# A change to a kernel

A Trainium2 kernel in raw Bass. Each change is traced through the code before it is run; then its result is given, and at the end why.

## The inputs

From the reference program:

~~~python
D_MODEL = 1024
BATCH = 1
SEQ = 256
DEPTH = 1
HEAD_DIM = 64
N_HEADS_MOBA = 8
N_HEADS_SB = 8
W_MOBA = N_HEADS_MOBA * HEAD_DIM
W_SB = N_HEADS_SB * HEAD_DIM
MOBA_BLOCK = 256
MOBA_TOPK = 3
Q_CHUNK = 128
PEER_HEADS = 8
PEER_NKEYS = 128
PEER_N_EXPERTS = PEER_NKEYS * PEER_NKEYS
PEER_QDIM = 256
PEER_HALF = PEER_QDIM // 2
PEER_TOPK = 16
PEER_TOK_CHUNK = 128
RMS_EPS = 1e-6
IN_SPLITS = [W_MOBA, W_MOBA, W_MOBA, W_SB, W_SB, W_SB, D_MODEL, D_MODEL]
IN_WIDTH = sum(IN_SPLITS)
DEPTH_2 = 2
GRID_W = 64
CTX_LEN = 256
N_MIXERS = 3
FFN_HIDDEN = -(-8 * D_MODEL // (3 * 256)) * 256
CONV_WIDTH = 3
MLA_HEADS = D_MODEL // 64
MLA_Q_LORA = 3 * D_MODEL // 4
MLA_KV_LORA = D_MODEL // 4
MLA_NOPE = 64
MLA_ROPE = 32
MLA_V = 64
DIFF_HEADS = 8
DIFF_HEAD_DIM = D_MODEL // (2 * DIFF_HEADS)
ROPE_THETA = 10000.0
NORM_EPS = 1e-6
Q_BLOCK = 128
_drawn_inputs = setup_inputs
def setup_inputs(seed=0):
    out = dict(first_inputs(seed))
    for name, value in second_inputs(seed + 1).items():
        if name != "x":
            out[name + "_2"] = value
    return out
def setup_inputs(seed=0):
    import zlib
    import numpy as np
    out = dict(_drawn_inputs(seed))
    spreads = {}
    factors = {'norm1_g': 3.566,
     'norm2_g': 2.682,
     'final_norm_g': 4.859,
     'ctx_2': 4.269,
     'norm_mix_g_2': 4.061,
     'norm_ffn_g_2': 19.633,
     'conv_b_2': 32.649,
     'mla_q_norm_g_2': 31.418,
     'mla_kv_norm_g_2': 42.054,
     'mla_qn_nope_g_2': 41.968,
     'mla_qn_rope_g_2': 64.0,
     'mla_kn_nope_g_2': 51.268,
     'mla_kn_rope_g_2': 52.587}
    for name, (base, spread) in spreads.items():
        noise = np.random.default_rng([zlib.crc32(name.encode()), seed]).standard_normal(out[name].shape)
        drawn = base * np.exp(spread * noise) if base else spread * noise
        out[name] = jnp.asarray(drawn.astype(out[name].dtype))
    for name, factor in factors.items():
        out[name] = (out[name] * factor).astype(out[name].dtype)
    return out
~~~

## The kernel

This version passes the check below. Parts that the changes do not touch are left out, as marked.

~~~python
from contextlib import ExitStack
import numpy as np
import concourse.bass as bass
from concourse import mybir
P = 128
T = 256
D = 1024
KD = D // P
HID = 2816
KH = HID // P
HEADS = 8
DH = 64
# ... lines 13 to 50 left out
for _s in range(1, FIRST):
    EARLY += [("qkv", _s)] + mod_turns(_s - 1)
for _s in range(HALVES + 3):
    EARLY += mod_turns(beat_mods(_s)[0])
    if _s in BEAT:
        EARLY.append(chunk_name(BEAT[_s]))
    EARLY += mod_turns(beat_mods(_s)[1])
    if _s >= 4 and _s % 2 == 0:
        EARLY.append(("pair", (_s - 4) // 2))
    if 2 <= _s < HALVES + 2:
        EARLY.append(("turn", _s - 2))
LAST_MODS = [[43], [44], [45], [46, 47]]
OUTS = []
for _n, _s in enumerate((("out_moba", 0), ("out_moba", 2), ("out_sb", 0), ("out_sb", 2))):
    OUTS += [_s, (_s[0], _s[1] + 1)]
    for _j in LAST_MODS[_n]:
        OUTS += mod_turns(_j)
OUTS.append(("mod_turn", MOD_QUADS - 1))
MLAG = 2
MATT = []
for _s in range(MH + MLAG + 1):
    if _s >= MLAG + 2 and _s % 2 == 0:
        MATT.append(("pair", (_s - MLAG - 2) // 2))
    if 0 <= _s - MLAG < MH:
        MATT += [("turn", 2 * (_s - MLAG)), ("turn", 2 * (_s - MLAG) + 1)]
KV_FIRST = 6
QUADS = MH // 4
KVQ = ([("kv", _n) for _n in range(2 * KV_FIRST)] + [("q", _n) for _n in range(2 * QUADS)]
       + [("kv", _n) for _n in range(2 * KV_FIRST, MH)])
KV_CHUNKS = [(0, range(0, 4)), (1, range(4, 6)), (10, range(6, 8))]
SIDE = ["kv_ones", "kpe_mean", "kpe_turn", "q_ones"] + [("key_mean", _n) for _n in range(KV_FIRST)]
for _n in range(QUADS):
    SIDE += [("rope_turn", _n - 1)] if _n else []
    SIDE += [("nope_mean", _n), ("rope_mean", _n)]
SIDE += [("key_mean", _n) for _n in range(KV_FIRST, MH // 2)] + [("rope_turn", QUADS - 1)]
ROOTS = [_x for _x in SIDE if "turn" not in _x[0] and _x != "kpe_turn"]
UP_FIRST = 8
def layer0(s, first):
    ups = [(f"up_{s}", 22, 22)] if s == "lat" else [("up_ctx", 24, UP_FIRST), ("turn_p", 0, 2), ("up_rest", 0, 22 - UP_FIRST)]
    outs = [("conv_out_ctx", 4, 4)] if s == "ctx" else [("conv_outs", 0, len(CONV_OUTS)), ("conv_out_lat", 4, 0)]
    return first + outs + [(f"ffnnorm_{s}", 0, 1)] + ups + [(f"down_{s}", 11, 4)]
PEER = []
for _s in range(8):
    PEER.append(("peer_q", _s))
    if _s == 1:
        PEER += [("turn_x2", _g) for _g in range(2)]
    if _s >= 3 and _s % 2 == 1:
        PEER.append(("peer_scores", _s // 2 - 1))
PEER += [("peer_scores", _g) for _g in range(3, 8)]
MIXES = [("turn_ctx", _g) for _g in range(4)] + [("mix", 0), ("mixnorm_ctx", 0), ("mix", 1), ("mix", 2), ("mix", 3)]
CONV_OUTS = [("conv_out_lat", 0), ("mixnorm1_ctx", 0)] + [("conv_out_lat", _s) for _s in range(1, 4)]
NORMS = ["norm1", "mixnorm_ctx", "norm2", "ffnnorm_ctx", "mixnorm_lat", "mixnorm1_ctx", "ffnnorm_lat", "ffnnorm1"]
SUMS = ["mixnorm_ctx", "ffnnorm_ctx", "mixnorm1_ctx"]
STREAMS = ["norm1", "norm2", "ffnnorm_lat", "mixnorm1_lat", "ffnnorm1"]
STAGES = ([("turn_x", 0, 4), ("vectors", 0, 2), ("norm1", 0, 1), ("early", 0, len(EARLY)), ("qkv", 12, 0),
           ("gates", 8, 0), ("outs", 0, len(OUTS)), ("out_moba", 2, 0), ("out_sb", 2, 0), ("mixes", 0, len(MIXES)), ("mix", 4, 0),
           ("norm2", 0, 1), ("turn_keys", 0, 4),
           ("peer", 0, len(PEER)), ("peer_q", 8, 0)]
          + layer0("ctx", [("conv_in_ctx", 12, 12)])
          + layer0("lat", [("mixnorm_lat", 0, 1), ("conv_in_lat", 12, 12)])
          + [("mixnorm1_lat", 0, 1), ("mla_in", 5, 6),
             ("heads", 11, 0), ("kvq", 0, len(KVQ)),
             ("mla_attention", 0, len(MATT)), ("mla_out", 4, 4), ("ffnnorm1", 0, 1), ("up_1", 22, 22),
             ("down_1", 11, 4), ("turn_out", 0, 4)])
CHUNK = firsts([(n, c) for n, c, _ in STAGES])
GROUP = firsts([(n, g) for n, _, g in STAGES])
PLACE = {x: GROUP["early"] + n for n, x in enumerate(EARLY)} | {x: GROUP["outs"] + n for n, x in enumerate(OUTS)} | {x: GROUP["peer"] + n for n, x in enumerate(PEER)}
PLACE |= {x: GROUP["kvq"] + n for n, x in enumerate(KVQ)}
PLACE |= {x: GROUP["mixes"] + n for n, x in enumerate(MIXES)} | {x: GROUP["conv_outs"] + n for n, x in enumerate(CONV_OUTS)}
PLACE |= {("up_ctx", s): GROUP["up_rest"] + s - UP_FIRST for s in range(UP_FIRST, 22)}
def group(stage, s):
    return PLACE[stage, s] if (stage, s) in PLACE else GROUP[stage] + s
RUNS = [("qkv", 20), ("mix", 4), ("peer_q", 8), ("conv_in_lat", 12), ("up_lat", 33), ("up_1", 33)]
NORM_RUNS = ["qkv", "peer_q", "conv_in_lat", "up_lat", "up_1"]
RUN_OF = {"qkv": ("qkv", 0), "gates": ("qkv", 12), "mix": ("mix", 0), "peer_q": ("peer_q", 0), "conv_in_lat": ("conv_in_lat", 0), "up_lat": ("up_lat", 0), "down_lat": ("up_lat", 22),
          "up_1": ("up_1", 0), "down_1": ("up_1", 22)}
SPLIT_BEFORE = {}
_count = [0] * SLOTS
for _run, _n in RUNS:
    SPLIT_BEFORE[_run] = list(_count)
    for _j in range(_n):
        _count[(CHUNK[_run] + _j) % SLOTS] += 1
SLOTS_P = 256
# ... lines 134 to 148 stand in the diff
LOW_AT = [248, 252]
UP_COLS = [D, D, HID - 2 * D]
def deep_out(kind, s):
    if kind == "conv_in":
        return 4 * (s // 4), D
    if kind == "conv_out":
        return 0, D
    cols = UP_COLS[s // 8]
# ... lines 157 to 162 stand in the diff
    return [(kind, s) for kind, s, at in CTX_AT if at == n]
SCORED = [6, 5, 5, 0]
SEEN = [slice(0, P), slice(P, P + T)]
PACK = P + T
VROWS = firsts([("norm1", 8), ("norm2", 8), ("final", 8), ("mix", 16), ("ffn", 16), ("conv_k", 24),
                ("conv_b", 8), ("q_lat", 6), ("kv_lat", 2), ("c", 8), ("c_ctx", 8), ("qn", 1), ("qr", 1), ("kn", 1), ("kr", 1),
                ("end", 0)])
CCOLS = firsts([("ident", 128), ("ones", 256), ("mean", 128), ("mean_rope", 128), ("turn", 128), ("cos", T), ("sin", T),
                ("iota", 16), ("row", 4), ("eps", 1), ("eps2", 1), ("end", 0),
                ("dist", P + T), ("strict", P + T), ("all", 0)])
def constants():
    c = np.zeros((P, CCOLS["all"]), np.float32)
    def put(name, a):
        c[:a.shape[0], CCOLS[name]:CCOLS[name] + a.shape[1]] = a
    put("ident", np.eye(P))
    put("ones", np.ones((P, 256)))
    put("mean", np.kron(np.eye(2), np.full((NOPE, NOPE), 1.0 / NOPE)))
    put("mean_rope", np.kron(np.eye(4), np.full((ROPE, ROPE), 1.0 / ROPE)))
    axis, half = ROPE // 2, ROPE // 4
    turn = np.zeros((ROPE, ROPE))
    for a in range(2):
        for j in range(half):
            lo = a * axis + j
            turn[lo, lo + half] = -1.0
            turn[lo + half, lo] = 1.0
    put("turn", np.kron(np.eye(4), turn.T))
    inv = np.float32(10000.0) ** (-np.arange(0, axis, 2, dtype=np.float32) / np.float32(axis))
    t = np.arange(T)
    ang = np.concatenate([(t // 64).astype(np.float32)[:, None] * inv] * 2
                         + [(t % 64).astype(np.float32)[:, None] * inv] * 2, axis=1)
    put("cos", np.tile(np.cos(ang).T, (4, 1)))
    put("sin", np.tile(np.sin(ang).T, (4, 1)))
    for tile in range(2):
        s = np.arange(P * (tile + 1))[None, :]
        q = (tile * P + np.arange(P))[:, None]
        put_at = SEEN[tile].start
        c[:, CCOLS["dist"] + put_at:CCOLS["dist"] + put_at + s.size] = np.where(s <= q, q - s, BIG)
        c[:, CCOLS["strict"] + put_at:CCOLS["strict"] + put_at + s.size] = np.where(s < q, 0.0, -BIG)
    c[:, CCOLS["iota"]:CCOLS["iota"] + 16] = np.arange(16)
    r = np.arange(P)[:, None]
    put("row", np.concatenate([(r % 64 == 32 * half + np.arange(2)[None, :]) for half in range(2)], axis=1).astype(np.float32))
    c[:, CCOLS["eps"]] = EPS
    c[:, CCOLS["eps2"]] = EPS * EPS
    return c
def program(nc, w, consts_dram, out_dram):
    with ExitStack() as ctx:
        def sb(name, shape, dt=F32):
            return ctx.enter_context(nc.sbuf_tensor(name, shape, dt))
        def sem(name):
            return ctx.enter_context(nc.semaphore(name))
        bank = [ctx.enter_context(nc.psum_tensor(f"bank{b}", [P, 512], F32)) for b in range(BANKS)]
        wide = [ctx.enter_context(nc.psum_tensor(f"wide{b}", [P, 1024], F32)) for b in range(2)]
        sbank = [wide[b // 2][:, 512 * (b % 2):512 * (b % 2) + 512] for b in range(4)]
        ring, ring_at = [], []
        for s in range(SLOTS):
            ring.append(sb(f"weights{s}", [P, SLOT]))
            ring_at.append(nc.sbuf_base - 4 * SLOT)
        consts = sb("consts", [P, CCOLS["end"]])
        vec = sb("vec", [P, VROWS["end"]])
        cvec = sb("cvec", [P, KD, 32])
        modb = sb("modb", [P, 96])
        mod = sb("mod", [P, 2, 48, 2])
        gmod = sb("gmod", [P, 2, 2, KD, 2])
        h_lat = sb("h_lat", [P, KD, T])
        h_ctx = sb("h_ctx", [P, KD, T])
        nrm = sb("nrm", [P, 2 * KD * T])
        sq = sb("sq", [P, KD, T])
        std = sb("std", [P, 2, 2 * T])
        rstd = sb("rstd", [P, 2, 2 * T])
        gfin = sb("gfin", [P, 2, KD])
        small_root = sb("small_root", [P, 1])
        idx = sb("idx", [P, SLOTS_P], U32)
        gates_p = sb("gates_p", [P, SLOTS_P])
        dots = sb("dots", [P, 16])
        gelus = sb("gelus", [P, 16])
        wts = sb("wts", [P, 16])
        top_scratch = sb("top_scratch", [P, 288])
        rows_m = sb("rows_m", [P, D])
        big = sb("big", [P, 10368])
        big_at = nc.sbuf_base - 4 * 10368
        more = sb("more", [P, 18432])
# ... lines 244 to 384 left out
        v_landed = [sem(f"v_landed{j}") for j in range(VBUFS)]
# ... lines 386 to 478 left out
        def _(sp):
# ... lines 480 to 506 left out
                load_deep("down_ctx", w["ffn_w_down_2"][0], 11)
            def load_ffn(up, down, layer):
                gv = w["ffn_w_gate_2"][layer].rearrange("(k p) n -> p k n", p=P)
                uv = w["ffn_w_up_2"][layer].rearrange("(k p) n -> p k n", p=P)
                for j, s, i in steps(sp, 0, 11, 2):
                    load(up, 2 * s, i, gv[:, :, bass.ds(j * WIDE, WIDE)], (KD, WIDE))
                    load(up, 2 * s + 1, i, uv[:, :, bass.ds(j * WIDE, WIDE)], (KD, WIDE))
                load_deep(down, w["ffn_w_down_2"][layer], 11)
            def load_layer0(s, first):
                mv = w["conv_w_in_2"][0].rearrange("(k p) n -> p k n", p=P)
                for c in range(2):
                    load(first, c, 0, mv[:, :, c * WIDE:(c + 1) * WIDE], (KD, WIDE))
                sp.wait_ge(v_landed[(SLOTS_P - 1) % VBUFS], 16 * ((SLOTS_P - 1) // VBUFS + 1))
                for j, c, i in steps(sp, 2, 10):
                    load(first, c, i, mv[:, :, bass.ds(j * WIDE, WIDE)], (KD, WIDE))
                load_wide(f"conv_out_{s}", w["conv_w_out_2"][0], 4)
                load_ffn(f"up_{s}", f"down_{s}", 0)
            for b in range(SLOTS):
                sp.sem_inc(w_free[b], 1)
            sp.dma_start(x_tok, w["x"][0].rearrange("(a p) d -> p a d", p=P)).then_inc(s_tokens, 16)
            sp.dma_start(consts[:, :], consts_dram[:, 0:CCOLS["end"]]).then_inc(s_tokens, 16)
            wi = w["w_in"][0].rearrange("(k p) n -> p k n", p=P)
            for s in range(SLOTS):
                load("qkv", s, 0, wi[:, :, s * WIDE:(s + 1) * WIDE], (KD, WIDE))
            for s in range(SLOTS, 12):
                if s == 6:
                    sp.dma_start(masks, consts_dram[:, CCOLS["end"]:CCOLS["all"]]).then_inc(s_masks, 16)
                load("qkv", s, 0, wi[:, :, s * WIDE:(s + 1) * WIDE], (KD, WIDE))
            load_wide("gates", w["w_in"][0], 8, first=12 * WIDE)
            for stage, key in (("out_moba", "w_out_moba"), ("out_sb", "w_out_sb")):
                mv = w[key][0].rearrange("(k p) n -> p k n", p=P)
                for s in range(2):
                    load(stage, s, 0, mv[:, :, s * 512:(s + 1) * 512], (4, 512))
            wait_emptied(sp, "pair", HALVES // 2 - 1)
            sp.dma_start(ctx_tok, w["ctx_2"][0].rearrange("(a p) d -> p a d", p=P)).then_inc(s_context, 16)
            load_wide("mix", w["w_mix_out"][0], 4)
            sp.dma_start(keys, w["peer_sub_keys"][0].rearrange("h b n c -> n (h b) c")).then_inc(s_keys, 16)
            load_wide("peer_q", w["peer_w_q"][0], 8)
            load_context()
            load_layer0("lat", "conv_in_lat")
            mv = w["mla_w_in_2"][0].rearrange("(k p) n -> p k n", p=P)
            load("mla_in", 0, 0, mv[:, :, QLAT:QLAT + KVLAT], (KD, KVLAT))
            load("mla_in", 1, 0, mv[:, :, QLAT + KVLAT:QLAT + KVLAT + ROPE], (KD, ROPE))
            for s in range(3):
                load("mla_in", 2 + s, 0, mv[:, :, WIDE * s:WIDE * s + WIDE], (KD, WIDE))
            mv = w["mla_w_kv_up_2"][0].rearrange("(k p) n -> p k n", p=P)
            kvv = mv
            for s, pairs in KV_CHUNKS[0:2]:
                load("heads", s, 0, mv[:, :, 256 * pairs[0]:256 * pairs[-1] + 256], (2, 256 * len(pairs)))
            mv = w["mla_w_q_up_2"][0].rearrange("(k p) n -> p k n", p=P)
            for s in range(8):
                load("heads", 2 + s, 0, mv[:, :, 2 * QH * s:2 * QH * (s + 1)], (6, 2 * QH))
            s, pairs = KV_CHUNKS[2]
            load("heads", s, 0, kvv[:, :, 256 * pairs[0]:256 * pairs[-1] + 256], (2, 256 * len(pairs)))
            load_wide("mla_out", w["mla_w_out_2"][0], 4)
            load_ffn("up_1", "down_1", 1)
            wait_all_emptied(sp, "turn_out", 4)
            sp.dma_start(out_dram[0].rearrange("(a p) d -> p a d", p=P), out_tok).then_inc(s_out, 16)
            sp.wait_ge(s_out, 16)
        N_VECTORS = 16 * 24
        @block.gpsimd
        def _(pool):
            for j in range(2 * MODS):
                if j == 1:
                    pool.wait_ge(s_sq_free, 1)
                if j >= 3:
                    pool.wait_ge(s_mod_used, j - 2)
                quad, part = j // MOD_PARTS, j % MOD_PARTS
                mv = w["mod_w_2"][j // MODS].rearrange("(k p) n -> p k n", p=P)
                at = D * (quad % (MOD_QUADS // 2))
                nc.gpsimd.dma_start(mod_w[j % 3], mv[:, 2 * part:2 * part + 2, at:at + D]).then_inc(m_landed[j % 3], 16)
            def fetch(table, n, dst, landed):
                at = bass.IndirectOffsetOnAxis(ap=idx[:, n:n + 1], axis=0)
                nc.gpsimd.indirect_dma_start(out=dst, out_offset=None, in_=w[table][0], in_offset=at)\
                    .then_inc(landed, 16)
            def fetch_u(n):
                if n % TOPK == 0:
                    pool.wait_ge(s_group, n // TOPK + 1)
                if n >= UBUFS:
                    pool.wait_ge(s_dot, n - UBUFS + 1)
                fetch("peer_u", n, ubuf[n % UBUFS], u_landed[n % UBUFS])
            def fetch_v(n):
                if n >= VBUFS:
                    if by_vector(n):
                        pool.wait_ge(s_vadd, rows_by(by_vector, n - VBUFS + 1))
                    else:
                        pool.wait_ge(s_vdone, rows_by(by_tensor, n - VBUFS + 1))
                fetch("peer_v", n, vbuf[n % VBUFS], v_landed[n % VBUFS])
            wait_full(pool, "peer_q", 5)
            for n in range(UBUFS):
                fetch_u(n)
            wait_full(pool, "peer_q", 7)
            for n in range(SLOTS_P):
                fetch_v(n)
                if n + UBUFS < SLOTS_P:
                    fetch_u(n + UBUFS)
            for g in range(4):
                wait_full(pool, "down_lat", g)
            for n in range(4):
                rows = slice((96, 32, 64, 0)[n], (96, 32, 64, 0)[n] + 32)
                nc.gpsimd.memset(q[rows, n::4, :], 0.0).then_inc(s_kcat, 1)
                pool.wait_ge(s_kcat, n + 1)
            pool.wait_ge(s_kpe, 1)
            for half in range(2):
                rows = slice(64 - 64 * half, 128 - 64 * half)
                nc.gpsimd.tensor_copy(kcat[rows, half::2, :], kpe[rows, :].unsqueeze(1).to_broadcast([64, MH // 2, 2 * T]))\
                    .then_inc(s_kcat, 1)
                pool.wait_ge(s_kcat, 5 + half)
        @block.tensor
        def _(pe):
            def product(stage, rhs, kt, i, s, cols=WIDE, width=T, group=None):
                wt = ring[slot_of(stage, s)][:, 0:kt * cols].rearrange("p (k n) -> p k n", k=kt)
                g = s if group is None else group
                wait_weights(pe, stage, s, i)
                wait_free(pe, stage, g, i)
                b = bank[bank_of(stage, g)]
                for m in range(cols // P):
                    for k in range(kt):
                        mm = nc.tensor.matmul(b[:, m * width:(m + 1) * width], wt[:, k, m * P:(m + 1) * P],
                                              rhs(k), start=(k == 0), stop=(k == kt - 1))
                        if m == k == 0:
                            opens(stage, s, mm)
                mm.then_inc(full[bank_of(stage, g)], 1)
            def opens(stage, s, mm):
                if CHUNK[stage] + s > 0:
                    mm.then_inc(w_free[(CHUNK[stage] + s - 1) % SLOTS], 1)
            def products(stage, rhs, n, kt=KD):
                for j, s, i in steps(pe, 0, n):
                    product(stage, rhs, kt, i, s)
            def turns(stage, g, pieces):
                wait_free(pe, stage, g)
                b = bank[bank_of(stage, g)]
                for col, src in pieces:
                    n, m = src.shape[0], src.shape[1]
                    mm = nc.tensor.transpose(b[0:m, col:col + n], src, ident[0:n, 0:n])
                mm.then_inc(full[bank_of(stage, g)], 1)
            def norm(stage):
                pe.wait_ge(s_sq, SUMS.index(stage) + 1)
                wait_free(pe, stage, 0)
                b = bank[bank_of(stage, 0)]
                for k in range(KD):
                    mm = nc.tensor.matmul(b[:, 0:T], ones[:, 0:P], sq[:, k, 0:T], start=(k == 0), stop=(k == KD - 1))
                mm.then_inc(full[bank_of(stage, 0)], 1)
            def norm_stream(stage):
                wait_free(pe, stage, 0)
                b = bank[bank_of(stage, 0)]
                for g in range(4):
                    pe.wait_ge(s_bank_sq, 4 * STREAMS.index(stage) + g + 1)
                    for k in (2 * g, 2 * g + 1):
                        mm = nc.tensor.matmul(b[:, 0:T], ones[:, 0:P], sq[:, k, :], start=(k == 0), stop=(k == KD - 1))
                mm.then_inc(full[bank_of(stage, 0)], 1)
            def three(out, hi, lo, b, cut, start, stop, high=None, **more_args):
                high = w_hi[b] if high is None else high
                first = nc.tensor.matmul(out, cut(high), hi, start=start, stop=False, **more_args)
                nc.tensor.matmul(out, cut(w_lo[b]),
                                 hi, start=False, stop=False, **more_args)
                return first, nc.tensor.matmul(out, cut(high), lo, start=False, stop=stop, **more_args)
            def product_split(stage, i, s, n=None):
                _, _, slot, count = split_of(stage, s)
                pe.wait_ge(w_split[slot], i + count)
                wait_free(pe, stage, s, i)
                b = bank[bank_of(stage, s)]
                for m in range(2):
                    for k in range(KD):
                        if n is not None and m == 0:
                            pe.wait_ge(s_x_lo, KD * n + k + 1)
                        first, mm = three(
# ... lines 674 to 714 left out
            def ffn_split(up, dn, n):
                first_pair(up, n + 3)
                for j, s, i in steps(pe, 1, 10, 2):
                    for half in range(2):
                        product_split(up, i, 2 * s + half)
# ... lines 720 to 876 left out
            for s in range(4):
                product_split("mix", 0, s)
                if s == 0:
                    norm("mixnorm_ctx")
# ... lines 881 to 926 left out
            def ctx_part(kind, s):
                if kind == "conv_in":
                    if s == 0:
                        pe.wait_ge(s_norm, 2)
                    deep_chunk("conv_in", s, con)
                if kind == "conv_out":
                    if s == 0:
                        pe.wait_ge(s_conv, 4)
                    deep_chunk("conv_out", s, lambda n: cproj[:, n, :])
                if kind == "norm":
                    norm("ffnnorm_ctx")
                if kind == "up":
                    if s == 0:
                        pe.wait_ge(s_norm, 4)
                    deep_chunk("up", s, con)
# ... lines 942 to 955 left out
            for n in range(SLOTS_P):
                if n == P:
                    pe.wait_ge(s_ptok, 2)
                if by_tensor(n):
                    pe.wait_ge(s_diag, rows_by(by_tensor, n + 1))
                    pe.wait_ge(v_landed[n % VBUFS], 16 * (n // VBUFS + 1))
                    for c in range(2):
                        mm = nc.tensor.matmul(vo[:, 512 * c:512 * c + 512], diags[n % DIAGS],
                                              vbuf[n % VBUFS][:, 512 * c:512 * c + 512],
# ... lines 965 to 972 left out
                if n % P == P - 1:
                    pe.wait_ge(s_vadd, rows_by(by_vector, n + 1))
# ... lines 975 to 996 left out
            for s in range(4):
                product("conv_out_lat", convolved if s == 0 else lambda k: cproj[:, k, :], KD, 0, s)
                if s == 0:
                    norm("mixnorm1_ctx")
# ... lines 1001 to 1178 left out
        def _(act):
# ... lines 1180 to 1232 left out
            def gated(up, dn, n):
                for j, s, i in steps(act, 0, 11, 2):
                    high(up, 2 * s + 3, i)
                    high(up, 2 * s + 4, i)
                    act.wait_ge(s_hid, j + (11 * n + 1))
                    leave(up, 2 * s, hid_raw[:, s % 2], i, func=ACT.Silu)
# ... lines 1239 to 1352 left out
            def ctx_part(kind, s):
                if kind == "conv_in" and s % 4 == 3:
                    for g in range(s - 3, s + 1):
                        leave("conv_in_ctx", g, cproj[:, 2 * g:2 * g + 2, :])
                if kind == "norm":
                    root("ffnnorm_ctx", D)
                if kind == "up" and s % 8 == 3:
                    first, cols = deep_out("up", s)
# ... lines 1361 to 1364 left out
            for quad in range(SLOTS_P // 4):
# ... lines 1366 to 1371 left out
                for n in range(4 * quad, 4 * quad + 4):
                    if by_vector(n):
# ... lines 1374 to 1500 left out
        def _(v):
# ... lines 1502 to 1562 left out
            def hidden_split(up, dn, n):
                for j, s, i in steps(v, 0, 11, 2):
                    low(up, 2 * s + 3, i)
                    low(up, 2 * s + 4, i)
                    wait_full(v, up, 2 * s + 1, i)
                    wait_emptied(v, up, 2 * s, i)
                    b = bank_of(up, 2 * s + 1)
                    raw = hid_raw[:, s % 2]
                    tt(raw, raw, bank[b][:, :].rearrange("p (a t) -> p a t", a=2), ALU.mult).then_inc(free[b], 1)
                    wait_emptied(v, up, 2 * s + 1, i)
# ... lines 1573 to 1776 left out
            def weigh(quad):
                v.wait_ge(s_gelu, quad + 1)
                lo = 4 * (quad % 4)
                tt(wts[:, lo:lo + 4], gelus[:, lo:lo + 4], gates_p[:, 4 * quad:4 * quad + 4], ALU.mult)\
                    .then_inc(s_wts, 1)
            def add_row(n):
                v.wait_ge(s_wts, n // 4 + 1)
                v.wait_ge(v_landed[n % VBUFS], 16 * (n // VBUFS + 1))
                row = vbuf[n % VBUFS].rearrange("p (k t) -> p k t", k=4)
                wt = wts[:, n % 16:n % 16 + 1]
                if n % P == 1:
                    if n > P:
                        v.wait_ge(s_vsum, 2 * (n // P))
                    done = nc.vector.tensor_scalar(vsum, row, wt, None, ALU.mult)
                else:
                    v.wait_ge(s_vadd, rows_by(by_vector, n))
                    done = nc.vector.scalar_tensor_tensor(vsum, row, wt, vsum, ALU.mult, ALU.add)
                done.then_inc(s_vadd, 1)
            def add_first_tile():
                for g in range(2):
                    wait_full(v, "turn_p", g)
                    b = bank_of("turn_p", g)
                    here = h_lat[:, 4 * g:4 * g + 4, 0:P]
                    tt(here, here, bank[b][:, :].rearrange("p (k n) -> p k n", k=4), ALU.add).then_inc(free[b], 1)
            def add_last_tile():
                for c in range(2):
                    v.wait_ge(s_pturn, 1 + c)
                    here = h_lat[:, 4 * c:4 * c + 4, P:2 * P]
                    tt(here, here, wide[1][:, 512 * c:512 * c + 512].rearrange("p (k n) -> p k n", k=4), ALU.add)\
                        .then_inc(s_padd, 1)
            def final_gains():
                wait_emptied(v, "turn_p", 1)
                fin = vec[:, VROWS["final"]:VROWS["final"] + KD]
                tt(gfin[:, 0, :], fin, gmod[:, 0, 0, :, 0], ALU.mult)
                settle(tt(gfin[:, 1, :], fin, fin, ALU.mult))
                settle(nc.vector.tensor_scalar(gfin[:, 1, :], gfin[:, 1, :], EPS, None, ALU.add))
                for k in range(KD):
                    last = nc.vector.tensor_scalar(onesg[:, k, :], ones[:, 0:P], gfin[:, 1, k:k + 1], None, ALU.mult)
                last.then_inc(s_gfin, 1)
            def ctx_part(kind, s):
                if kind == "convolve":
                    convolve_pair("ctx", 8 + s)
                if kind == "conv_out" and s == 3:
                    residual("conv_out_ctx", 0, 0, h_ctx, 1)
                    squares_ctx()
                if kind == "norm":
                    norm_ctx("ffnnorm_ctx", 0, 1)
                if kind == "down" and s == 10:
                    residual("down_ctx", 0, 1, h_ctx, 1)
                if kind == "up" and s % 8 == 7:
                    gate_bank, cols = deep_out("up", s - 4)
                    up_bank, _ = deep_out("up", s)
                    for g in range(cols // WIDE):
                        hidden_pair(s - 7 + 2 * g, gate_bank + g, up_bank + g)
            for at in range(4):
                choose(0, at)
                if at < 3:
                    low("peer_q", 5 + at)
            choose(1, 0)
            to_choose = [(g, at) for g in range(2, GROUPS_P) for at in range(4)]
            v.wait_ge(s_xtile, 1)
            wait_emptied(v, "turn_x2", 1)
            for n in range(SLOTS_P):
                if n == P:
                    v.wait_ge(s_xtile, 2)
                v.wait_ge(u_landed[n % UBUFS], 16 * (n // UBUFS + 1))
                u = ubuf[n % UBUFS]
                nc.vector.tensor_tensor_reduce(u, u, wide[0][:, :], 1.0, 0.0, ALU.mult, ALU.add,
                                               dots[:, n % 16:n % 16 + 1]).then_inc(s_dot, 1)
                if n < 3:
                    choose(1, n + 1)
                if n >= 5 and n % 4 == 1:
                    weigh(n // 4 - 1)
                if n % 4 == 3:
                    if n == 3:
                        share(0)
                        share(1)
                    if n % TOPK == 3 and 2 <= n // TOPK + 1 < GROUPS_P:
                        share(n // TOPK + 1)
                    if n // 4 < len(to_choose):
# ... lines 1857 to 1862 stand in the diff
                for kind, s in ctx_at(n - LATER):
                    ctx_part(kind, s)
                for s, at in enumerate(LOW_AT):
                    if n == at:
                        low("conv_in_lat", s)
            weigh(SLOTS_P // 4 - 1)
            for n in range(SLOTS_P - LATER, SLOTS_P):
                if by_vector(n) and n >= SLOTS_P - ADD_LATER:
                    add_row(n)
                for kind, s in ctx_at(n):
                    ctx_part(kind, s)
            add_last_tile()
            v.wait_ge(s_padd, 2)
            v.wait_ge(s_final_root, 1)
            norm_split(2, "mixnorm_lat", lambda k: gfin[:, 0, k:k + 1], lambda k: mod[:, 0, k, 0:1], std[:, 0, 0:T])
            wait_emptied(v, "mixnorm_lat", 0)
            settle(nc.vector.reciprocal(rstd[:, 1, 0:T], std[:, 1, 0:T]))
            for k in range(KD):
                last = nc.vector.scalar_tensor_tensor(h_lat[:, k, :], h_lat[:, k, :], vcol("final", k), rstd[:, 1, 0:T],
                                                      ALU.mult, ALU.mult)
            settle(last)
            squares_ctx()
            for j, s, i in steps(v, 0, 8):
                low("conv_in_lat", s + 3, i)
            low("conv_in_lat", 11)
            for s in range(8, 12):
                convolve_pair("lat", s)
            for g in range(4):
                residual_bank("conv_out_lat", 0, 0, h_lat, 0, g)
                if g == 0:
                    norm_ctx("mixnorm1_ctx", 1, 0)
                elif g < 3:
                    low("up_lat", g - 1)
            wait_all_emptied(v, "conv_out_lat", 4)
            mod_norm_split(3, "ffnnorm_lat", 0, 1)
            hidden_split("up_lat", "down_lat", 0)
            residual("down_lat", 0, 1, h_lat, 0)
            wait_emptied(v, "mixnorm1_lat", 0)
            settle(nc.vector.reciprocal(rstd[:, 0, 0:T], std[:, 0, 0:T]))
            for k in range(KD):
                nc.vector.scalar_tensor_tensor(lat(k), h_lat[:, k, :], gmod[:, 1, 0, k, 0:1], rstd[:, 0, 0:T],
                                               ALU.mult, ALU.mult).then_inc(s_lat_scaled, 1)
            def inverse_root(x, width=2 * T):
                n = ROOTS.index(x)
                v.wait_ge(s_root, n + 1)
                dst = rstd[:, n % 2, 0:width]
                nc.vector.reciprocal(dst, std[:, n % 2, 0:width]).then_inc(s_inverse, 1)
                v.wait_ge(s_inverse, n + 1)
                return dst
            def scaled(dst, src, gain, by):
                return nc.vector.scalar_tensor_tensor(dst, src, gain, by, ALU.mult, ALU.mult)
            root = inverse_root("kv_ones")
            for k in range(2):
                b = bank_of("mla_in", k)
                scaled(kvlat[:, k, :], bank[b][:, :], vcol("kv_lat", k), root).then_inc(free[b], 1)
                wait_emptied(v, "mla_in", k)
                v.sem_inc(s_kvlat, 1)
            root = inverse_root("kpe_mean")
            b = bank_of("mla_in", 2)
            scaled(kpe, bank[b][:, :], vcol("kr", 0), root).then_inc(free[b], 1)
            wait_emptied(v, "mla_in", 2)
            v.sem_inc(s_kpe_n, 1)
            def rotate(x, here, spare):
                wait_side_full(v, x)
                b = side_bank(x)
                tt(spare, side[b][:, 0:T], sin, ALU.mult).then_inc(side_free[b], 1)
                settle(tt(here, here, cos, ALU.mult))
            rotate("kpe_turn", kpe[:, T:2 * T], turned[:, 0, :])
            tt(kpe[:, T:2 * T], kpe[:, T:2 * T], turned[:, 0, :], ALU.add).then_inc(s_kpe, 1)
            root = inverse_root("q_ones", T)
            for k in range(6):
                last = scaled(qlat[:, k, :], qlat[:, k, :], vcol("q_lat", k), root)
            last.then_inc(s_qlat, 1)
            def kv_pair(n):
                root = inverse_root(("key_mean", n))
                b = bank_of("kv", 2 * n)
                for rows, h in ((slice(0, NOPE), 2 * n), (slice(NOPE, P), 2 * n + 1)):
                    last = scaled(kcat[rows, h, :], bank[b][rows, :], vcol("kn", 0)[rows], root[rows])
                last.then_inc(free[b], 1)
                wait_emptied(v, "kv", 2 * n)
# ... lines 1943 to 2009 left out
~~~

## The check

Each version is built for the chip and then run in the instruction-level simulator with its race detector on. The run must end, and the outputs must be finite and agree with the reference within bounds. A version can fail by a data race, a semaphore race, a deadlock, NaN or inf, wrong values, a read of memory that it has not written, or a refusal by the build. The simulator fills memory that was never written with NaN and refuses most reads of bytes that still belong to an earlier tile.

## Change 1, to the kernel above

~~~diff
--- before.py
+++ after.py
@@ -134,15 +134,16 @@
 GROUPS_P = SLOTS_P // TOPK
 UBUFS, VBUFS, DIAGS = 6, 8, 8
 ADD_LATER = 5
+TENSOR_SPANS = [(44, 66), (78, 102), (131, 147)]
 def by_vector(n):
-    return n % 2 == 1
+    return n % 2 == 1 and not any(a <= n < b for a, b in TENSOR_SPANS)
 def rows_by(by, n):
     return sum(1 for m in range(n) if by(m))
 def by_tensor(n):
     return not by_vector(n)
-CTX_AT = ([("conv_in", _s, 4 * _s) for _s in range(12)] + [("convolve", _g, 44 + 2 * _g) for _g in range(4)]
-          + [("conv_out", _s, 62 + 4 * _s) for _s in range(4)]
-          + [("norm", 0, 90)] + [("up", _s, 98 + 4 * _s) for _s in range(8)]
+CTX_AT = ([("conv_in", _s, 4 * _s) for _s in range(12)] + [("convolve", _g, 44 + 3 * _g) for _g in range(4)]
+          + [("conv_out", _s, 64 + 4 * _s) for _s in range(4)]
+          + [("norm", 0, 92)] + [("up", _s, 100 + 4 * _s) for _s in range(8)]
           + [("up", _s, 133 + 4 * (_s - 8)) for _s in range(8, 24)]
           + [("down", _s, 200 + 4 * _s) for _s in range(11)])
 HIGH_AT = [243, 247]
@@ -157,6 +158,7 @@
     return 8 * (s // 8) + s // 4 % 2 * (cols // WIDE), cols
 LATER = 10
 TURN_AT = 131
+GAINS_AT = 151
 SQUARE_FIRST = 160
 FIRST_SUMS = SLOTS_P - 3
 def ctx_at(n):
@@ -1857,6 +1859,7 @@
                         choose(*to_choose[n // 4])
                 if n == TURN_AT + LATER:
                     add_first_tile()
+                if n == GAINS_AT:
                     final_gains()
                 if n >= ADD_LATER and by_vector(n - ADD_LATER):
                     add_row(n - ADD_LATER)
~~~

### Trace

1. The diff, hunk by hunk.
 - `TENSOR_SPANS` plus `by_vector`: odd rows in 44..65, 78..101 and 131..146 move from VectorE to TensorE. This touches `vbuf`, `diags`, `s_vadd`, `s_vdone`, `s_diag` and `vsum`.
 - `CTX_AT`: convolve goes to 44, 47, 50, 53; conv_out to 64, 68, 72, 76; norm to 92; the first eight ups to 100..128.
 - `GAINS_AT = 151`: a new constant.
 - `final_gains()` moves from vector iteration 141 to 151. It touches `gfin`, `onesg` and `s_gfin`.

2. First row of each vector sum. `if n % P == 1` starts `vsum` with a plain multiply. Is row 1 or 129 now in a span? Row 1 lies below 44 and row 129 below 131, so both remain vector rows. `vsum` is initialised in both tiles, closed by `done = nc.vector.tensor_scalar(vsum, row, wt, None, ALU.mult)`.

3. Sum counts. `add_row` waits for `rows_by(by_vector, n)`. For row 67 that is the odd rows 1..43, which is 22, and row 67 raises it to 23. TensorE at 127 waits for `rows_by(by_vector, 128)`: 64 odd rows less 11 and 12, so 41. VectorE reaches row 127 at iteration 132 and supplies that count. The sums agree.

4. Reuse of `vbuf`. `fetch_v(n)` refills slot `n % 8`, whose last owner is row n-8. The branch, however, is chosen by `by_vector(n)`. Under plain parity, n and n-8 had the same consumer. With spans they can differ, in both directions.

5. Direction vector to tensor: n = 45, old row 37. The pool waits on `s_vdone` for `rows_by(by_tensor, 38)` = 19, which says nothing of row 37. Does something else cover it? In the preceding pool iteration, `fetch_u(50)` waited for `s_dot` at 45, so dot 44 is complete. VectorE issued `add_row(37)` in iteration 42, ahead of dots 43 and 44. The Trainium skill's TensorE page gives VectorE as a strict FIFO, and the increment rides on dot 44. In general `s_dot >= n` puts `add_row(n-8)` behind it. The same holds at 79..85 and 131..137. These entries are covered.

6. Direction tensor to vector: n = 67, slot 3, old row 59. Row 59 is in (44, 66), so TensorE reads it as the moving operand in `vbuf[n % VBUFS][:, 512 * c:512 * c + 512]`. Row 67 is a vector row, so the pool executes `pool.wait_ge(s_vadd, rows_by(by_vector, n - VBUFS + 1))` with `rows_by(by_vector, 60)` = 22. Those are rows 1..43, finished long before. The wait does not mention row 59.

7. Do other pool waits order row 59? `fetch_v(66)` came before and waited for `rows_by(by_tensor, 59)`, whose last counted row is 58. `fetch_u(72)` waited for `s_dot` at 67, so dot 66 is complete. On VectorE, iteration 65 ran `weigh(15)`, which needs `s_gelu` at 16. Gelus depend on dots; even if the unprinted ScalarE body puts the diagonals of quad 14 ahead of that, the diagonal of row 59 being written is not TensorE having read `vbuf[3]`. The context parts VectorE has run by then are `ctx_at` up to 55, the convolves, fed by TensorE work at rows up to 44. None reaches row 59.

8. Consequence: the gather of row 67 may write `vbuf[3]` while TensorE is still to read, or is reading, row 59. Waiting for row 58 leaves exactly row 59 open. The same gap follows at 69, 71, 73 (old rows 61, 63, 65), at 103..109, and at 147..153. Also `v_landed[3]` can take the increments of row 67 before TensorE's wait for 128 is passed; the DMA page warns of two transfers in flight sharing one semaphore.

9. Context schedule. The last convolve is at vector iteration 63, conv_out at TensorE row 64. The first up at row 100 needs `s_norm` from vector iteration 102; dot 102 needs `fetch_u(102)`, behind `fetch_v(96)`, behind row 88. No cycle shows. Up 7 at 128 still precedes `TURN_AT` 131.

10. `final_gains` at 151 still follows `add_first_tile` at 141 and precedes `SQUARE_FIRST = 160`. The consumer of `s_gfin` is in left-out lines; the printed lines show no fault here.

11. Weighing. The unordered write of row 67 over row 59 exists on every schedule as a missing edge, whether or not bytes actually get lost. The mixed `v_landed` increments are a secondary effect of the same missing wait. Stale values would follow only on unlucky timing. The forecast is a data race between the `peer_v` gather and TensorE's read of `vbuf[3]`, first met at row 67.

Verdict before the run: it fails with a data race (chance of passing: 6 in 100).

### Result

The version failed with a data race.

~~~text
RaceCondition: Single-core race (core 0)
WRITE(more) without proper synchronization with prior op READ(more) which is PE instruction #2341, but this WRITE is only synchronized with PE instructions through #2340. The current op is SDMA packets on SWDGE queue 0 (qPoolDynamic) engines 0,1,2,3,4,5,6,7,8,9,10,11,12,13,14,15 (#188 on engine 0).
Prior Instruction I-5561 :  PE Matmult wait:S[v_landed3]>=128 out=[dt.float32@wide1_set:[[1024, 128], [1, 512]]] in=[dt.float32@more_set+1024:[[18432, 128], [1, 512]], dt.float32@rstd_set+896:[[1024, 128], [1, 128]]] start_tensor_calc=False stop_tensor_calc=False tile_size=(128, 128) tile_position=(0, 0) 
Current Instruction I-1303 :  PL DMACopy out=[dt.float32@more_set+1024:[[18432, 128], [1, 1024]]] in=[dt.float32@in_peer_v_dram_set:[[1024, 16384], [1, 1024]], dt.uint32@idx_set+67:[[256, 128], [1, 1]], R[Pool_last_index_1301]] queue=qPoolDynamic mode=Copy oob_is_err=True cce_op=AluOpType.bypass single_packet=False ant_dge_precooked=False  update:S[v_landed3]+=16
~~~

## Trying a fix

Steps 6 to 8 found it: the current `DMACopy` with `idx_set+67` overwrites row 59, read by PE #2341; the #2340 bound is row 58's. `fetch_v` must choose its semaphore by the slot's old row. That single test also serves the later span exits.

~~~diff
--- before.py
+++ after.py
@@ -590,5 +590,5 @@
             def fetch_v(n):
                 if n >= VBUFS:
-                    if by_vector(n):
+                    if by_vector(n - VBUFS):
                         pool.wait_ge(s_vadd, rows_by(by_vector, n - VBUFS + 1))
                     else:
~~~

Row 67 now waits on `s_vdone` through row 59, and row 45 on `s_vadd` through row 37; the existing counts already end at the old row. `v_landed` increments gain the same order. Row 37 is added at iteration 42, whose dot row was fetched earlier, so no cycle appears. The left-out diagonal code and the moved `final_gains` could still hide a second fault, which the printed lines make less likely. Chance of passing: 83 in 100.

The patched version passed the check.

The run confirms the one-line patch; the patched version was not run on a chip. It cures the fault: the refill now waits for the consumer of the row it overwrites. All of the change stays. Given up is only the overlap of a refill with that consumer, which was unsafe at the span exits. No other printed line needs mending. The forecast's doubt about left-out diagonal code did not show in this check. The line that raises `s_vdone` is left out as well, so that its count through row 59 follows both matmuls of that row rests on the pass.

## Why change 1 failed

The rule comes from the code's slot reuse and from the Trainium skill's overview, which calls unsynchronised access to the same memory a real hazard: a refill waits for the slot's previous consumer. Before the change `n % 2 == 1` gave n and n - 8 the same parity, hence the same consumer. A chip may let TensorE read the new row's data in place of the old; not run.

The trace in hindsight. Step 6 decided it, with the old row's consumer and a wait on the other engine's semaphore; step 7 held in ruling out the other waits. The gaps listed in step 8 recount correctly.

Step 11's "Stale values" fits only the mixed increments, by which TensorE's wait for 128 could pass before all of row 59 has landed. For the reported overwrite it names the wrong direction: TensorE would read data that is too new, since the gather overwrites a row not yet read.

Step 8's mixed `v_landed[3]` increments are gone in the patched version, because the refill comes after the matmul that waited on the earlier count. Step 5's entries, already covered through `s_dot`, now also have a direct wait on `s_vadd`.

Step 7's ScalarE remark and step 9's TensorE order rested partly on left-out lines. The patched version keeps the new schedule and `GAINS_AT`, and its pass settles the doubts of steps 9 and 10 for the simulator.

To carry over. When a change moves rows of a shared buffer ring from one consuming engine to another, check that each refill is ordered after the last read of the slot's previous row, n - 8 here. The semaphore of that row's consumer does it, and so does another wait that follows the read, as `s_dot` did in step 5; a wait picked by the new row's consumer need not.
